# A change to a kernel

A Trainium2 kernel in Tile. Each change is traced through the code before it is run; then its result is given, and at the end why.

## The reference

~~~python
import numpy as np
def setup_inputs():
    batch, heads, seq, dim = (8, 12, 1024, 64)
    return {'Q': np.random.randn(batch, heads, seq, dim).astype(np.float32), 'K': np.random.randn(batch, heads, seq, dim).astype(np.float32), 'V': np.random.randn(batch, heads, seq, dim).astype(np.float32), 'stride': 64}
def reference(Q: np.ndarray, K: np.ndarray, V: np.ndarray, stride: int) -> np.ndarray:
    batch, heads, seq, dim = Q.shape
    scale = 1.0 / np.sqrt(dim)
    result = np.zeros_like(V)
    for i in range(seq):
        attend_positions = np.arange(0, seq, stride)
        q = Q[:, :, i:i + 1, :].copy()
        k = K[:, :, attend_positions, :].copy()
        v = V[:, :, attend_positions, :].copy()
        scores = np.einsum('bhqd,bhkd->bhqk', q, k) * scale
        weights = np.exp(scores - np.max(scores, axis=-1, keepdims=True))
        weights = weights / (np.sum(weights, axis=-1, keepdims=True) + 1e-10)
        result[:, :, i, :] = np.einsum('bhqk,bhkd->bhqd', weights, v)[:, :, 0, :]
    return result.astype(np.float32)
import numpy as _np_drawn
_drawn = setup_inputs
def setup_inputs():
    _np_drawn.random.seed(228257001)
    return _drawn()
~~~

## The kernel

This version passes the check below.

~~~python
import dataclasses
import math
from contextlib import ExitStack
import concourse.bass as bass
import concourse.tile as tile
from concourse import bass_utils, mybir
from concourse._compat import with_exitstack
FP32 = mybir.dt.float32
BF16 = mybir.dt.bfloat16
I16 = mybir.dt.int16
I32 = mybir.dt.int32
AF = mybir.ActivationFunctionType
ALU = mybir.AluOpType
def _ap_with(ap: bass.AP, new_ap, extra_offset: int = 0) -> bass.AP:
    return dataclasses.replace(
        ap, ap=[list(p) for p in new_ap], offset=ap.offset + extra_offset
    )
def _copy(nc, out: bass.AP, in_: bass.AP):
    sides = [
        mybir.BassSymbolicTensorAccessPattern(
            ap=side.ap, dtype=side.dtype, bass_ap=side,
            is_dma=True, for_custom_bir_dma=True,
        )
        for side in (in_, out)
    ]
    return nc.sync.add_instruction(
        mybir.InstDMACopy(
            name=nc.get_next_instruction_name(), engine=mybir.EngineType.SP,
            ins=sides[:1], outs=sides[1:], queue="qSPDynamicHW",
            mode="Copy",
        )
    )
class Program:
    ENGINES = ("PE", "DVE", "ACT", "POOL", "SP")
    def __init__(self, nc, tc):
        self.nc, self.tc, self.ops = nc, tc, []
        self.writer, self.readers = {}, {}
    def op(self, engine, fn, reads=(), writes=(), after=(), lane=None, gate=None, gates=(), times=1, looped=False, last=False):
        i = len(self.ops)
        deps, own = set(after), set()
        for k in reads:
            deps.add(self.writer.get(k))
            own.add(self.writer.get(k))
        for k in writes:
            deps.update(self.readers.get(k, ()))
            deps.add(self.writer.get(k))
            own.add(self.writer.get(k))
        deps.discard(None)
        for k in reads:
            self.readers.setdefault(k, []).append(i)
        for k in writes:
            self.writer[k], self.readers[k] = i, []
        self.ops.append(dict(
            engine=engine, fn=fn, lane=lane or engine, deps=deps, own=own,
            gate=gate, gates=gates, times=times, last=last, looped=looped,
        ))
        return i
    def plan(self):
        known = {e: {} for e in self.ENGINES}
        before = {e: {} for e in self.ENGINES}
        signals = set()
        carriers = {}
        for i, o in enumerate(self.ops):
            if o["gate"]:
                carriers.setdefault(o["gate"], []).extend([i] * o["times"])
        def learn(e, d):
            for k, v in self.ops[d]["done"].items():
                known[e][k] = max(known[e].get(k, -1), v)
        for i, o in enumerate(self.ops):
            e, waits, gate_waits = o["engine"], [], list(o["gates"])
            for gate, n in o["gates"]:
                assert carriers[gate][n - 1] < i, (i, gate, n)
                learn(e, carriers[gate][n - 1])
            for d in sorted(o["deps"], reverse=True):
                p = self.ops[d]
                if p["lane"] == e and (e == "PE" or d not in o["own"]):
                    continue
                if known[e].get(p["lane"], -1) >= d:
                    continue
                assert not o["looped"], ("needs more gates", i, e, d, p["lane"])
                while d is not None and self.ops[d]["gate"]:
                    later = (j for j in range(d + 1, i) if self.ops[j]["lane"] == p["lane"])
                    d = next(later, None)
                if d is None:
                    raise AssertionError(("nothing behind the gate", i, e, p["gate"]))
                else:
                    waits.append(d)
                learn(e, d)
            o["waits"], o["gates"] = waits, gate_waits
            signals.update(waits)
            done = dict(known[e])
            if o["lane"] == e:
                for k, v in before[e].items():
                    done[k] = max(done.get(k, -1), v)
                before[e] = done
            done[o["lane"]] = i
            o["done"] = done
        counts = {}
        for i, o in enumerate(self.ops):
            transfer = o["lane"] != o["engine"]
            o["step"] = 16 if transfer else int(i in signals or o["engine"] == "PE" or o["last"])
            if o["gate"]:
                assert not transfer and i not in signals, (i, o)
                o["step"] = 0
            assert o["step"] or o["gate"] or not o["looped"], (i, o)
            if o["step"]:
                counts[o["lane"]] = counts.get(o["lane"], 0) + o["step"]
            o["count"] = counts.get(o["lane"], 0)
        return counts, list(carriers)
    def emit(self, loop):
        nc = self.nc
        engines = {
            "PE": nc.tensor, "DVE": nc.vector, "ACT": nc.scalar,
            "POOL": nc.gpsimd, "SP": nc.sync,
        }
        counts, names = self.plan()
        sems = {lane: nc.alloc_semaphore(f"at_{lane}") for lane in counts}
        gates = {name: nc.alloc_semaphore(f"gate_{name}") for name in names}
        with self.tc.tile_critical(no_gpsimd_drain=True):
            for e in ("ACT", "DVE", "POOL"):
                engines[e].addr_align(128, max_nops=0)
            begun = False
            for o in self.ops:
                if o["looped"]:
                    if not begun:
                        loop(sems, gates)
                        begun = True
                    continue
                for gate, n in o["gates"]:
                    assert o["engine"] == "PE" and not begun
                    engines[o["engine"]].wait_ge(gates[gate], n)
                for d in o["waits"]:
                    p = self.ops[d]
                    engines[o["engine"]].wait_ge(sems[p["lane"]], p["count"])
                r = o["fn"]()
                if o["gate"]:
                    r.then_inc(gates[o["gate"]], o["times"])
                elif o["step"]:
                    r.then_inc(sems[o["lane"]], o["step"])
            nc.sync.wait_ge(sems["ACT"], counts["ACT"])
        stores = [(sems[lane], n) for lane, n in counts.items() if lane.startswith("out")]
        return stores, [*sems.values(), *gates.values()]
@with_exitstack
def kernel_body(
    ctx: ExitStack,
    tc: tile.TileContext,
    Q: bass.AP,
    K: bass.AP,
    V: bass.AP,
    stride: int,
    out: bass.AP,
):
    nc = tc.nc
    B, H, S, D = Q.shape
    NK = S // stride
    scale = 1.0 / math.sqrt(D)
    P = 128
    HG = 4
    NG = B * H // HG
    NC = NG // 2
    SD = S * D
    TURN = 2
    assert B * H == NG * HG and S == 1024 and D == 64 and NK == 16 and NG % TURN == 0
    BUFS = 16
    RUN = 4
    assert NG % RUN == 0 and BUFS % RUN == 0
    sb = ctx.enter_context(tc.tile_pool(name="sb", bufs=1))
    ps = ctx.enter_context(tc.tile_pool(name="ps", bufs=1, space=bass.MemoryType.PSUM))
    edge = sb.tile([P, 32], FP32, name="edge")
    quads = [sb.tile([P, RUN, 32 * D], FP32, name=f"quad{i}") for i in range(BUFS // RUN)]
    qn = [quads[i // RUN][:, i % RUN] for i in range(BUFS)]
    k_raw = sb.tile([P, NC, D], FP32, name="k_raw")
    k_bf, k_r = [sb.tile([P, NC, D], BF16, name=f"k_half{i}") for i in range(2)]
    v_raw = sb.tile([P, NC, D], FP32, name="v_raw")
    qb = [sb.tile([P, 32 * D], BF16, name=f"qb{i}") for i in range(2)]
    qt = [sb.tile([P, 32 * D], BF16, name=f"qt{i}") for i in range(2)]
    identity = sb.tile([P, P], BF16, name="identity")
    sel = sb.tile([P, 2], FP32, name="sel")
    k_t = sb.tile([P, NG + 4, 2, 4 * NK], BF16, name="k_t")
    v_all = sb.tile([P, NG + 4, 4, D], BF16, name="v_all")
    top = [sb.tile([P, 32], FP32, name=f"top{i}") for i in range(2)]
    low = sb.tile([P, 32, NK], FP32, name="low")
    ex = [sb.tile([P, 32, NK], FP32, name=f"ex{i}") for i in range(2)]
    total = [sb.tile([P, 32], FP32, name=f"total{i}") for i in range(2)]
    rec = [sb.tile([P, 32], FP32, name=f"rec{i}") for i in range(2)]
    wt_all = sb.tile([P, 2, 32, NK], BF16, name="wt_all")
    wt = [wt_all[:, i] for i in range(2)]
    wb_all = sb.tile([P, 2, 8, P], BF16, name="wb_all")
    wb = [wb_all[:, i] for i in range(2)]
    sc_ps = [ps.tile([P, 512], FP32, name=f"sc{i}") for i in range(2)]
    tp_ps = [ps.tile([P, 8, D], BF16, name=f"tp{i}") for i in range(2)]
    o_ps = ps.tile([P, 4, 512], FP32, name="o")
    prog = Program(nc, tc)
    op = prog.op
    def load(g):
        n = 32
        op("SP", lambda: _copy(
            nc, qn[g % BUFS],
            _ap_with(Q, [[HG * SD // n, n], [1, HG * SD // n]], g * HG * SD),
        ), writes=[f"qn{g % BUFS}{h}" for h in range(2)], lane=f"q{g % BUFS}")
    kv_src = [[stride * D, P], [2 * HG * SD, NC], [1, D]]
    def load_rows(name, tile_, src, lane):
        op("SP", lambda: _copy(
            nc, tile_, _ap_with(src, kv_src),
        ), writes=[name], lane=lane)
    load_rows("k_raw", k_raw, K, "k")
    load(0)
    load_rows("v_raw", v_raw, V, "v")
    for g in range(1, BUFS):
        load(g)
    op("POOL", lambda: nc.gpsimd.memset(identity, 0.0), writes=["identity"])
    op("POOL", lambda: nc.gpsimd.affine_select(
        out=identity, in_=identity, compare_op=ALU.not_equal, fill=1.0, base=0,
        pattern=[[-1, P]], channel_multiplier=1,
    ), reads=["identity"], writes=["identity"])
    op("DVE", lambda: nc.vector.memset(k_t, 0.0),
       writes=[f"k_t{c}{s}" for c in range(2) for s in range(4)])
    op("DVE", lambda: nc.vector.memset(wt_all, 0.0), writes=["wt0", "wt1"])
    op("DVE", lambda: nc.vector.memset(wb_all, 0.0),
       writes=[f"wb{i}{a}" for i in range(2) for a in range(2)])
    op("DVE", lambda: nc.vector.tensor_reduce(
        out=sel, in_=identity.rearrange("p (q h k) -> p h q k", h=2, k=NK),
        op=ALU.max, axis=mybir.AxisListType.XY,
    ), reads=["identity"], writes=["sel"])
    op("POOL", lambda: nc.gpsimd.memset(v_all, 0.0),
       writes=[f"v{c}{a}{b}{m}" for c in range(2) for a in range(2) for b in range(2) for m in range(2 - c)] + ["none"])
    def key_rows():
        op("ACT", lambda: nc.scalar.copy(k_bf, k_raw), reads=["k_raw"], writes=["k_bf"])
        op("DVE", lambda: nc.vector.transpose(
            k_r.rearrange("p n d -> p (n d)").bitcast(I32),
            k_bf.rearrange("p n d -> p (n d)").bitcast(I32),
        ), reads=["k_bf"], writes=["k_r"])
    def keys(c, h, engine):
        src, dst = 32 * (2 * c + h // 2), 32 * h
        col = NK * h
        fn = {"DVE": nc.vector.tensor_copy, "ACT": nc.scalar.copy}[engine]
        op(engine, lambda: fn(
            k_t[dst : dst + 32, c : NG : 2, :, col : col + NK],
            k_r[src : src + 32].rearrange(
                "p n (a k f) -> p a n f k", a=2, f=2
            )[:, h % 2],
        ), reads=["k_r"], writes=[f"k_t{c}{h}"])
    parts = ((slice(0, 2), slice(2, NC)), (slice(0, NC),))
    apart = []
    def values(c, a, b, m):
        src, dst, part = 32 * (2 * c + b), 32 * (2 * a + b), parts[c][m]
        op("POOL", lambda: nc.gpsimd.tensor_copy(
            out=v_all[dst : dst + 32, 3 + c + 2 * part.start : 3 + c + 2 * part.stop - 1 : 2, 2 * a + b],
            in_=v_raw[src : src + 32, part],
        ), reads=["v_raw"] + apart, writes=[f"v{c}{a}{b}{m}"])
        apart[:] = [f"v{c}{a}{b}{m}"]
    half = 16 * D
    def cast(g, shared):
        q, b = qn[g % BUFS], qb[g % 2]
        if shared:
            op("ACT", lambda: nc.scalar.copy(b[:, half:], q[:, half:]),
               reads=[f"qn{g % BUFS}1"], writes=[f"qb{g % 2}1"])
            op("POOL", lambda: nc.gpsimd.tensor_copy(out=b[:, 0:half], in_=q[:, 0:half]),
               reads=[f"qn{g % BUFS}0"], writes=[f"qb{g % 2}0"])
        else:
            op("POOL", lambda: nc.gpsimd.tensor_copy(out=b, in_=q),
               reads=[f"qn{g % BUFS}{h}" for h in range(2)] + apart,
               writes=[f"qb{g % 2}{h}" for h in range(2)])
            apart[:] = [f"qb{g % 2}0"]
    def transpose(g):
        k_in = {0: "0", 1: "1"}.get(g)
        words = qt[g % 2].bitcast(I32)
        if g >= NG:
            op("DVE", lambda: nc.vector.memset(edge[:, g - NG : g - NG + 1], 0.0), gate="turned", times=1 if g == NG else 3)
            return
        op("DVE", lambda: nc.vector.transpose(
            _ap_with(words, [words.ap[0], [1, 2], [D, 16], [2, 32]]), qb[g % 2].bitcast(I32),
        ), reads=[f"qb{g % 2}0", f"qb{g % 2}1"] + [f"k_t{k_in}{h}" for h in range(4) if k_in],
           writes=[f"qt{g % 2}"], gate="turned")
    def score_products(g, k):
        for i in range(8):
            for f in range(2):
                r = nc.tensor.matmul(
                    sc_ps[g % 2][:, 64 * i : 64 * i + 64],
                    lhsT=_ap_with(qt[g % 2], [qt[g % 2].ap[0], [2, P]], extra_offset=2 * P * i + f),
                    rhs=k_t[:, k, f], start=f == 0, stop=f == 1,
                )
        return r
    def scores(g):
        op("PE", None, reads=[f"qt{g % 2}"] + [f"k_t{g % 2}{h}" for h in range(4)],
           writes=[f"sc{g % 2}"], gates=[("turned", g + 1)], looped=True)
    def largest(g):
        s = sc_ps[g % 2].rearrange("p (t k) -> p t k", k=NK)
        m = top[g % 2]
        op("DVE", lambda: nc.vector.tensor_reduce(
            out=m, in_=s, op=ALU.max, axis=mybir.AxisListType.X,
        ), reads=[f"sc{g % 2}"], writes=[f"top{g % 2}"])
        op("DVE", lambda: nc.vector.tensor_tensor(
            out=low, in0=s, in1=m.unsqueeze(2).to_broadcast([P, 32, NK]), op=ALU.subtract,
        ), reads=[f"sc{g % 2}", f"top{g % 2}"], writes=["low"])
    def raise_(g):
        op("ACT", lambda: nc.scalar.activation(
            out=ex[g % 2], in_=low, func=AF.Exp, bias=0.0, scale=scale,
        ), reads=["low"], writes=[f"ex{g % 2}"])
    def sums(g):
        op("DVE", lambda: nc.vector.tensor_reduce(
            out=total[g % 2], in_=ex[g % 2], op=ALU.add, axis=mybir.AxisListType.X,
        ), reads=[f"ex{g % 2}"], writes=[f"total{g % 2}"])
        op("DVE", lambda: nc.vector.reciprocal(rec[g % 2], total[g % 2]),
           reads=[f"total{g % 2}"], writes=[f"rec{g % 2}"])
    def weights(g):
        op("POOL", lambda: nc.gpsimd.tensor_tensor(
            out=wt[g % 2], in0=ex[g % 2],
            in1=rec[g % 2].unsqueeze(2).to_broadcast([P, 32, NK]), op=ALU.mult,
        ), reads=[f"ex{g % 2}", f"rec{g % 2}"] + [k for k in apart if k[0] == "v"], writes=[f"wt{g % 2}"], gate="weighted", times=1 if g < NG - 1 else 3)
    def turn_products(g):
        for c in range(4):
            r = nc.tensor.transpose(
                tp_ps[g % 2][:, 2 * c : 2 * c + 2].rearrange("p a b -> p (a b)"),
                wt[g % 2][:, 8 * c : 8 * c + 8].rearrange("p t k -> p (t k)"), identity,
            )
        return r
    def turn(g):
        op("PE", None, reads=[f"wt{g % 2}", "identity"], writes=[f"tp{g % 2}"],
           gates=[("weighted", g + 1)] if g >= 0 else [], looped=True)
    def spread(g):
        for a in range(2):
            op("ACT", lambda a=a: nc.scalar.activation(
                out=wb[g % 2][:, :, 64 * a : 64 * a + 64], in_=tp_ps[g % 2],
                func=AF.Copy, scale=sel[:, a : a + 1],
            ), reads=[f"tp{g % 2}", "sel"], writes=[f"wb{g % 2}{a}"])
    def output_products(g, k, n):
        for c in range(2 * n, 2 * n + 2):
            for u in range(2):
                r = nc.tensor.matmul(
                    _ap_with(
                        o_ps, [o_ps.ap[0], [128, 2], [256, 2], [1, D]],
                        extra_offset=512 * c + D * u,
                    ),
                    lhsT=wb[g % 2][:, 2 * c + u],
                    rhs=v_all[:, k].rearrange("p s d -> p (s d)"), start=True, stop=True,
                )
        return r
    def outputs(g, n):
        op("PE", None, reads=[f"wb{g % 2}0", f"wb{g % 2}1"] + [
               f"v{g % 2}{a}{b}{int(g >= 4 and not g % 2)}" if 0 <= g < NG else "none" for a in range(2) for b in range(2)
           ], writes=[f"o{n}"], gates=[(f"free{n}", g + 1)] if g >= 0 else [], looped=True)
    def evict(g, n):
        to = qn[g % BUFS].rearrange("p (b c x d) -> p c b (x d)", b=2, c=4, d=D)
        half = slice(2 * n, 2 * n + 2)
        plain = g >= NG - 1 - 2 * n
        ready = [f"wb{(g + 1) % 2}0", f"wb{(g + 1) % 2}1"] * (n == 0)
        op("ACT", lambda: nc.scalar.copy(
            to[:, half], o_ps[:, half].rearrange("p c (b x) -> p c b x", b=2)
        ), reads=[f"o{n}"] + ready, writes=[f"qn{g % BUFS}{n}"],
           gate=None if plain else f"free{n}", last=g == NG - 1 and n == 1)
        if plain:
            free([f"qn{g % BUFS}{n}"], n)
    def free(reads, n):
        op("ACT", lambda: nc.scalar.nop(), reads=reads, gate=f"free{n}")
    def send(g):
        o = quads[g % BUFS // RUN]
        return _copy(
            nc,
            _ap_with(out, [[16 * D, P], [2 * SD, 2 * RUN], [1, 16 * D]], g * HG * SD),
            _ap_with(o, [o.ap[0], [1, 1], [1, 32 * RUN * D]]),
        )
    def store(g):
        op("SP", lambda: send(g), lane=f"out{g % BUFS // RUN}",
           reads=[f"qn{i % BUFS}{h}" for i in range(g, g + RUN) for h in range(2)])
    def idle(i):
        scores(i)
        turn(i - 2)
        for n in range(2):
            outputs(i - 3, n)
    key_rows()
    for h in range(4):
        keys(0, h, "ACT")
    cast(0, True)
    transpose(0)
    for h in range(4):
        keys(1, h, "ACT")
    cast(1, True)
    idle(0)
    largest(0)
    raise_(0)
    transpose(1)
    idle(1)
    cast(2, True)
    sums(0)
    weights(0)
    early = dict(
        cast=(0, 1, 2), transpose=(0, 1), scores=(0, 1), largest=(0,), raise_=(0,), sums=(0,),
        weights=(0,),
    )
    quadrants = [[(c, a, b, m) for a in range(2) for b in range(2)] for c, m in ((0, 0), (1, 0), (0, 1))]
    VALUES = {0: quadrants[0], 1: quadrants[1][:2], 2: quadrants[1][2:], 3: quadrants[2][:2], 4: quadrants[2][2:]}
    turns = (NG + 4) // TURN
    def queue(g):
        if g % RUN < RUN - 1 or g == NG - 1:
            return
        turn_ = g // RUN
        store(g - RUN + 1)
        if 1 <= turn_ <= NG // RUN - BUFS // RUN:
            first = BUFS + (turn_ - 1) * RUN
            for n in range(first, first + RUN):
                load(n)
    def at(i, stage, lag):
        g = i - lag
        if g in early.get(stage, ()):
            return
        if stage == "transpose" and 0 <= g < NG + 2:
            transpose(g)
        elif stage == "scores" and 0 <= g < NG + 4:
            scores(g)
        elif stage == "weights" and 0 <= g < NG:
            weights(g)
        elif stage == "turn" and 0 <= g < NG + 2:
            turn(g)
        elif stage in ("outA", "outB") and -1 <= g < NG + 1:
            outputs(g, int(stage == "outB"))
        elif stage == "spread" and 0 <= g < NG:
            spread(g)
        elif stage in ("evA", "evB") and g == -1:
            n = int(stage == "evB")
            free(["wb00", "wb01"], n)
        elif stage in ("evA", "evB") and 0 <= g < NG:
            evict(g, int(stage == "evB"))
        elif stage == "cast" and 0 <= g < NG:
            cast(g, False)
        elif stage == "values" and g in VALUES:
            for q in VALUES[g]:
                values(*q)
        elif 0 <= g < NG and stage in stages:
            stages[stage](g)
    stages = dict(sums=sums, largest=largest, raise_=raise_, queue=queue)
    ORDER = "transpose0 cast-1 values2 turn3 spread3 sums2 outA4 largest1 evA4 outB4 evB4 scores0 weights2 raise_1 queue4".split()
    for i in range(1, NG + 5):
        for step in ORDER:
            name = step.rstrip("-0123456789")
            at(i, name, int(step[len(name):]))
    def pe_stream(sems, gates):
        pe = nc.tensor
        done = sems["PE"]
        pe.sem_inc(gates["weighted"], 2)
        for n in range(2):
            pe.sem_inc(gates[f"free{n}"], 3)
        with pe.Fori(0, turns) as turn_:
            for j in range(TURN):
                i = turn_ * TURN + j
                pe.wait_ge(gates["turned"], j + 1)
                score_products(j, i).then_inc(done, 1)
                pe.wait_ge(gates["weighted"], j + 1)
                turn_products(j).then_inc(done, 1)
                for n in range(2):
                    pe.wait_ge(gates[f"free{n}"], j + 1)
                    output_products(j + 1, i, n).then_inc(done, 1)
            for name in ("turned", "weighted", "free0", "free1"):
                pe.sem_inc(gates[name], -TURN)
    pending, sems = prog.emit(pe_stream)
    with tc.tile_critical(sync_engine=mybir.EngineType.Pool, no_gpsimd_drain=True) as landed:
        for sem, n in pending:
            nc.gpsimd.wait_ge(sem, n)
        nc.clear_and_free_semaphores(sems)
    tc.no_sync_barrier()
    end = send(NG - RUN)
    tc.declare_no_dep(end.ins, landed, reason="waits for the older stores alone")
_INS = ['Q', 'K', 'V', 'stride']
_OUTS = [((8, 12, 1024, 64), 'float32')]
_NUMBERS = {'stride': 64}
def kernel(**inputs):
    import numpy as _np
    import concourse.bacc as _bacc
    import concourse.tile as _tile
    from concourse import mybir as _mybir
    from concourse.bass_utils import run_bass_kernel_spmd as _run
    nc = _bacc.Bacc("TRN2", target_bir_lowering=False, num_devices=1)
    arrays, args = {}, []
    for name in _INS:
        if name in _NUMBERS:
            args.append(_NUMBERS[name])
            continue
        a = _np.ascontiguousarray(inputs[name])
        if a.dtype.kind in "iu":
            a = a.astype(_np.int64)
        arrays[f"in_{name}_dram"] = a
        args.append(nc.dram_tensor(f"in_{name}_dram", a.shape, _mybir.dt.from_np(a.dtype), kind="ExternalInput").ap())
    for i, (shape, dtype) in enumerate(_OUTS):
        dt = _mybir.dt.from_np(_np.dtype(dtype))
        args.append(nc.dram_tensor(f"out_{i}_dram", shape, dt, kind="ExternalOutput").ap())
    with _tile.TileContext(nc) as tc:
        kernel_body(tc, *args)
    r = _run(nc, [arrays], core_ids=[0])
    got = tuple(r.results[0][f"out_{i}_dram"] for i in range(len(_OUTS)))
    return got[0]
~~~

## The check

Each version is built for the chip and then run in the instruction-level simulator with its race detector on. The run must end, and the outputs must be finite and agree with the reference within bounds. A version can fail by a data race, a semaphore race, a deadlock, NaN or inf, wrong values, a read of memory that it has not written, or a refusal by the build. The simulator fills memory that was never written with NaN and refuses most reads of bytes that still belong to an earlier tile. Tile gives a tile its slot at its first write; tiles of one tag take their slots in the order in which the code first writes them, while other ready work may be reordered; a deadlock over slots is found when the kernel is built. The race detector takes semaphore waits and drains, with what follows from them, as order. Queue order serves between TensorE's matmuls and transposes, except in the row-tile case below; on another engine it does not order a compute instruction's write after an earlier compute instruction's read, whatever the distance. It also counts as data races, when nothing orders them, two engines on one PSUM bank and 32-partition quadrant, reads included; two matmuls from different row tiles of one tiling mode into one bank and quadrant; and two Pool instructions in which different Q7 cores both read or both write the same 16 partitions, the cores being counted from each operand's start partition. A wait on an engine's compute instruction covers its earlier compute instructions. Most reads of SBUF or PSUM bytes last written under another tensor's name are refused, padding included.

## Change 1, to the kernel above

~~~diff
--- before.py
+++ after.py
@@ -222,8 +222,8 @@
         out=sel, in_=identity.rearrange("p (q h k) -> p h q k", h=2, k=NK),
         op=ALU.max, axis=mybir.AxisListType.XY,
     ), reads=["identity"], writes=["sel"])
-    op("POOL", lambda: nc.gpsimd.memset(v_all, 0.0),
-       writes=[f"v{c}{a}{b}{m}" for c in range(2) for a in range(2) for b in range(2) for m in range(2 - c)] + ["none"])
+    op("POOL", lambda: nc.gpsimd.memset(v_all.rearrange("p g s d -> p (g s d)").bitcast(FP32), 0.0),
+       writes=[f"v{c}{a}{b}{m}" for c in range(2) for a in range(2) for b in range(2) for m in range(2)] + ["none"])
     def key_rows():
         op("ACT", lambda: nc.scalar.copy(k_bf, k_raw), reads=["k_raw"], writes=["k_bf"])
         op("DVE", lambda: nc.vector.transpose(
@@ -240,15 +240,17 @@
                 "p n (a k f) -> p a n f k", a=2, f=2
             )[:, h % 2],
         ), reads=["k_r"], writes=[f"k_t{c}{h}"])
-    parts = ((slice(0, 2), slice(2, NC)), (slice(0, NC),))
+    parts = (slice(0, 2), slice(2, NC))
     apart = []
-    def values(c, a, b, m):
-        src, dst, part = 32 * (2 * c + b), 32 * (2 * a + b), parts[c][m]
-        op("POOL", lambda: nc.gpsimd.tensor_copy(
-            out=v_all[dst : dst + 32, 3 + c + 2 * part.start : 3 + c + 2 * part.stop - 1 : 2, 2 * a + b],
-            in_=v_raw[src : src + 32, part],
-        ), reads=["v_raw"] + apart, writes=[f"v{c}{a}{b}{m}"])
-        apart[:] = [f"v{c}{a}{b}{m}"]
+    def values(c, a, b, m, engine="POOL"):
+        src, dst, part = 32 * (2 * c + b), 32 * (2 * a + b), parts[m]
+        fn = {"POOL": nc.gpsimd.tensor_copy, "ACT": nc.scalar.copy}[engine]
+        op(engine, lambda: fn(
+            v_all[dst : dst + 32, 3 + c + 2 * part.start : 3 + c + 2 * part.stop - 1 : 2, 2 * a + b],
+            v_raw[src : src + 32, part],
+        ), reads=["v_raw"] + apart * (engine == "POOL"), writes=[f"v{c}{a}{b}{m}"])
+        if engine == "POOL":
+            apart[:] = [f"v{c}{a}{b}{m}"]
     half = 16 * D
     def cast(g, shared):
         q, b = qn[g % BUFS], qb[g % 2]
@@ -338,7 +340,7 @@
         return r
     def outputs(g, n):
         op("PE", None, reads=[f"wb{g % 2}0", f"wb{g % 2}1"] + [
-               f"v{g % 2}{a}{b}{int(g >= 4 and not g % 2)}" if 0 <= g < NG else "none" for a in range(2) for b in range(2)
+               f"v{g % 2}{a}{b}{int(g >= 4)}" if 0 <= g < NG else "none" for a in range(2) for b in range(2)
            ], writes=[f"o{n}"], gates=[(f"free{n}", g + 1)] if g >= 0 else [], looped=True)
     def evict(g, n):
         to = qn[g % BUFS].rearrange("p (b c x d) -> p c b (x d)", b=2, c=4, d=D)
@@ -353,16 +355,15 @@
             free([f"qn{g % BUFS}{n}"], n)
     def free(reads, n):
         op("ACT", lambda: nc.scalar.nop(), reads=reads, gate=f"free{n}")
-    def send(g):
-        o = quads[g % BUFS // RUN]
+    def send(g, n):
         return _copy(
             nc,
-            _ap_with(out, [[16 * D, P], [2 * SD, 2 * RUN], [1, 16 * D]], g * HG * SD),
-            _ap_with(o, [o.ap[0], [1, 1], [1, 32 * RUN * D]]),
+            _ap_with(out, [[16 * D, P], [2 * SD, 2 * n], [1, 16 * D]], g * HG * SD),
+            _ap_with(qn[g % BUFS], [quads[0].ap[0], [1, 1], [1, 32 * n * D]]),
         )
-    def store(g):
-        op("SP", lambda: send(g), lane=f"out{g % BUFS // RUN}",
-           reads=[f"qn{i % BUFS}{h}" for i in range(g, g + RUN) for h in range(2)])
+    def store(g, n):
+        op("SP", lambda: send(g, n), lane=f"out{g % BUFS // n}of{n}",
+           reads=[f"qn{i % BUFS}{h}" for i in range(g, g + n) for h in range(2)])
     def idle(i):
         scores(i)
         turn(i - 2)
@@ -370,11 +371,15 @@
             outputs(i - 3, n)
     key_rows()
     for h in range(4):
-        keys(0, h, "ACT")
+        keys(0, h, "DVE")
     cast(0, True)
     transpose(0)
     for h in range(4):
         keys(1, h, "ACT")
+    for c in range(2):
+        for a in range(2):
+            for b in range(2):
+                values(c, a, b, 0)
     cast(1, True)
     idle(0)
     largest(0)
@@ -388,17 +393,19 @@
         cast=(0, 1, 2), transpose=(0, 1), scores=(0, 1), largest=(0,), raise_=(0,), sums=(0,),
         weights=(0,),
     )
-    quadrants = [[(c, a, b, m) for a in range(2) for b in range(2)] for c, m in ((0, 0), (1, 0), (0, 1))]
-    VALUES = {0: quadrants[0], 1: quadrants[1][:2], 2: quadrants[1][2:], 3: quadrants[2][:2], 4: quadrants[2][2:]}
+    small, large = [[(c, a, b, m) for c in range(2) for a in range(2) for b in range(2)] for m in range(2)]
+    VALUES = {0: [(*q, "ACT") for q in large[:2]], 1: [(*q, "ACT") for q in large[2:4]]}
+    VALUES.update((i + 2, [large[4 + i]]) for i in range(4))
     turns = (NG + 4) // TURN
+    STORES = [4, 2, 2, 4, 4, 4, 2, 2]
+    assert sum(STORES) == NG
+    STORED = {sum(STORES[: i + 1]) - 1: n for i, n in enumerate(STORES)}
     def queue(g):
-        if g % RUN < RUN - 1 or g == NG - 1:
+        if g not in STORED or g == NG - 1:
             return
-        turn_ = g // RUN
-        store(g - RUN + 1)
-        if 1 <= turn_ <= NG // RUN - BUFS // RUN:
-            first = BUFS + (turn_ - 1) * RUN
-            for n in range(first, first + RUN):
+        store(g - STORED[g] + 1, STORED[g])
+        if g == NG - BUFS - 1:
+            for n in range(BUFS, NG):
                 load(n)
     def at(i, stage, lag):
         g = i - lag
@@ -429,7 +436,7 @@
         elif 0 <= g < NG and stage in stages:
             stages[stage](g)
     stages = dict(sums=sums, largest=largest, raise_=raise_, queue=queue)
-    ORDER = "transpose0 cast-1 values2 turn3 spread3 sums2 outA4 largest1 evA4 outB4 evB4 scores0 weights2 raise_1 queue4".split()
+    ORDER = "transpose0 cast-1 turn3 spread3 sums2 values2 weights2 outA4 largest1 evA4 outB4 evB4 scores0 raise_1 queue4".split()
     for i in range(1, NG + 5):
         for step in ORDER:
             name = step.rstrip("-0123456789")
@@ -458,7 +465,7 @@
             nc.gpsimd.wait_ge(sem, n)
         nc.clear_and_free_semaphores(sems)
     tc.no_sync_barrier()
-    end = send(NG - RUN)
+    end = send(NG - STORES[-1], STORES[-1])
     tc.declare_no_dep(end.ins, landed, reason="waits for the older stores alone")
 _INS = ['Q', 'K', 'V', 'stride']
 _OUTS = [((8, 12, 1024, 64), 'float32')]
~~~

### Trace

**1. The diff, by hunk** (NG=24, NC=12, BUFS=16, RUN=4).
- `memset(v_all)` goes through an FP32 view; its keys gain `v1ab1`.
- `parts` is one split for both `c`; `values` takes an engine; only POOL calls read or set `apart`.
- `outputs` reads `v{g%2}ab{int(g>=4)}`.
- `send` and `store` take a length `n`; the source starts at `qn[g%16]`; lanes are `out…of{n}`.
- `keys(0,h)` moves from ACT to DVE.
- Eight POOL `values(c,a,b,0)` go in between `keys(1,…)` and `cast(1, True)`.
- `VALUES`: four large copies on ACT (i=2,3), four on POOL (i=4..7).
- `STORES`, `STORED`, `queue`: loads 16..23 all follow `queue(7)`.
- `ORDER`: `values2 weights2` move to directly after `sums2`.
- The final store is `send(22, 2)`.

**2. The memset.** A row of `v_all` holds 28·4·64 = 7168 bf16, or 3584 fp32 words. The tensor name and the zero bytes are unchanged. The new keys only add dependencies.

**3. Indices of `values`.** The destination slot is `3 + c + 2n`, and `output_products(j + 1, i, n)` reads `v_all[:, i]` for group i−3, so g = c+2n. m=0 covers g=0..3 and m=1 covers g=4..23, which matches `int(g >= 4)`. For c=1, m=1 the slice is 8:27:2, ten slots, against `v_raw[…, 2:12]`, ten rows. For c=1, m=0 it is 4:7:2, two against two. All sixteen (c,a,b,m) copies are issued: 8 + 2 + 2 + 4.

**4. Does a looped PE op trip `"needs more gates"`?**
- `scores(0)`: `transpose(0)` reads `k_t0h`, now written on its own lane. These are in `own`, so it waits on `at_DVE`, and gate `turned` 1 carries that to PE.
- `outputs(-3)` reads `"none"`: `transpose(0)` waited on the POOL half of `cast(0)`, which comes after the memset.
- `outputs(0)` (i=4): `turn(1)` learned `weights(1)`, later on POOL than the eight small copies.
- `outputs(4)` (i=8) needs the ACT copies of i=2,3: gate `free0` 5 is `evict(3,0)` at i=7, later on ACT.
- `outputs(5)` (i=9) needs the POOL copies up to i=7: `turn(6)` learned `weights(6)` of i=8.

Every dependency is known through a gate, and the assertion stays quiet.

**5. Moved and new copies on DVE and ACT.** `keys(0,h,"DVE")` has one SBUF input, 32 partitions starting at 0 or 32, output starting at 32h, and three free dims. It reads `k_r` after an own-lane wait on the DVE transpose, and its write waits on `memset(k_t)` through `own`. The ACT `values` read `v_raw` (a wait on lane `v`) and write after the POOL memset, a tracked dependency. They write slots 7, 9, … 25 while PE reads slots below 7 until `outputs(4)`, so the bytes are disjoint.

**6. The POOL stream in the prologue.** In order: memset `identity`, `affine_select`, memset `v_all`, `cast(0)` low half, eight `values`, `cast(1)` low half, `cast(2)` low half, `weights(0)`.
- `values(0,0,0,0)`: `apart` is empty, so it waits for `v_raw` and the memset only. It has src = dst = 0, so cores 0 and 1 take partitions 0–31, the same cores as in `cast(0)`. No conflict.
- `values(0,0,1,0)` reads `apart = ["v0000"]`, an own-lane wait that also covers `cast(0)`. Each later copy waits on the one before.
- The last, `values(1,1,1,0)`, has src = 32·3 = 96 and dst = 96. Counted from the operand's start, core 0 reads and writes partitions 96–111 and core 1 takes 112–127.

**7. Does `cast(1, True)` wait for that copy?** Its POOL op is
`nc.gpsimd.tensor_copy(out=b[:, 0:half], in_=q[:, 0:half])`, `reads=[f"qn{g % BUFS}0"], writes=[f"qb{g % 2}0"]`.
Only the unshared branch has `+ apart`. `qn10` was last written by `load(1)`. `qb10` has no earlier writer or reader. The single wait is `at_q1 >= 16`, and SP issued that load with no wait on POOL, so nothing follows from it about `values(1,1,1,0)`.

This cast starts at partition 0, so core 6 reads and writes 96–111 and core 7 takes 112–127. Different cores therefore both read and both write the same 16 partitions in two adjacent Pool instructions. The Trainium skill, page "GPSIMD Engine Reference", warns that consecutive Pool instructions are no barrier between the Q7 cores and asks for a wait on the earlier one's completion where the later one reads partitions that a different core wrote.

The rule as stated in the check goes by partitions, with no mention of bytes. The `apart` chain reflects this, since it links `qb`, `v_all` and `wt` instructions that share no tensor. The first wait on `v1110` comes at `weights(0)`, two Pool instructions later. Before the change no `values` preceded a shared cast. The pair is unordered on every schedule, and it is a data race.

**8. The POOL stream in the loop.** At i=2, `cast(3, False)` reads `apart` (`v1110`) and sets `qb10`. At i=4, `cast(5)` is followed by `values(1,0,0,1)`, which waits on it, and that wait covers `weights(1)`. `weights(2)` then waits on `v1001`. i=5..7 repeat this pattern, and from i=8 every Pool op starts at partition 0. The chain holds here.

**9. `weights2` moved earlier.** It still follows `sums(i-2)` and waits on `turn(i-4)` for `wt`. `raise_(i-1)` overwrites the `ex` that `weights(i-3)` read; ACT knows of it through `spread(i-3)`, which waited on `turn(i-3)`. PE's plan order remains turn, outputs, scores, as in `pe_stream`. All waits point to earlier ops, so no cycle forms.

**10. Stores.** `STORED` = {3:4, 5:2, 7:2, 11:4, 15:4, 19:4, 21:2, 23:2}.
- Lanes: (0,4) `out0of4`, (4,2) `out2of2`, (6,2) `out3of2`, (8,4) `out2of4`, (12,4) `out3of4`, (16,4) `out0of4` to 32, (20,2) `out2of2` to 32.
- Loads 16–19 wait `out0of4 >= 16`, loads 20–21 `out2of2 >= 16`, loads 22–23 `out3of2 >= 16`. A reused lane has its first 16 awaited by SP before the second store is issued.
- The loads are planned at i=11; `cast(16)` comes at i=15.
- Source of (6,2): offset 4096 plus 4096 elements ends at the 8192-element row end. Destination: 128·1024 = 2·SD per block, 2n blocks, 4n heads.
- Gated evictions: for g ≤ 19, `raise_(g+3)` stands behind `evict(g,1)` before `queue`. For g=21, `evict(21,1)` is plain (21 ≥ 24−1−2) and signals itself.
- `send(22,2)` follows `wait_ge(sems["ACT"], counts["ACT"])`, and Pool awaits all five `out` lanes.

The stores tile groups 0..23 exactly once.

**11. Weighing.** No plan assertion or operand rule was found that stops the build. Values, stores and semaphores close. A fault remains: `values(1,1,1,0)` against the POOL half of `cast(1, True)`, met in the prologue and independent of timing. The remaining doubt is whether the detector also requires shared bytes, which the stated rule does not. The forecast is a reported data race at that cast.

Verdict before the run: it fails with a data race (chance of passing: 14 in 100).

### Result

The version failed with a data race.

~~~text
RaceCondition: Serialization hazard (Pool instruction with Q7 core 0 reading SBUF partitions 96-111 then Pool instruction with Q7 core 6 reading SBUF partitions 96-111): the earlier instruction is Pool instruction #17 and engine Pool is only synchronized with Pool instructions through #16 when the current instruction issues; two Q7 cores both reading, or both writing, the same 16 SBUF partitions at the same time can corrupt data and hang the Pool engine (seen on trn2 hardware). Make the Pool engine wait for the earlier instruction's completion before it issues the current one.
Earlier instruction:
I-166 :  PL TensorCopy wait:S[at_POOL]>=11 out=[dt.bfloat16@v_all_77_set+689344:[[7168, 32], [512, 2], [1, 64]]] in=[dt.float32@v_raw_69_set+73728:[[768, 32], [1, 128]]] 
Current instruction:
I-170 :  PL TensorCopy wait:S[at_q1]>=16 out=[dt.bfloat16@qb1_71_set:[[2048, 128], [1, 1024]]] in=[dt.float32@quad0_62_set+2048:[[8192, 128], [1, 1024]]]  update:S[at_POOL]++1
~~~

## Trying a fix

Step 7 found this fault. The earlier instruction I-166 is `values(1,1,1,0)`, Q7 core 0 on partitions 96-111; the current I-170 is the POOL half of `cast(1, True)`, core 6 there, waiting only for `at_q1` >= 16. The shared cast lacks `+ apart`.

~~~diff
--- before.py
+++ after.py
@@ -259,5 +259,5 @@
                reads=[f"qn{g % BUFS}1"], writes=[f"qb{g % 2}1"])
             op("POOL", lambda: nc.gpsimd.tensor_copy(out=b[:, 0:half], in_=q[:, 0:half]),
-               reads=[f"qn{g % BUFS}0"], writes=[f"qb{g % 2}0"])
+               reads=[f"qn{g % BUFS}0"] + apart, writes=[f"qb{g % 2}0"])
         else:
             op("POOL", lambda: nc.gpsimd.tensor_copy(out=b, in_=q),
~~~

At `cast(1, True)` the list holds `v1110`, an own-lane dependency, so Pool waits for that copy and everything before it. At `cast(0, True)` the list is empty; at `cast(2, True)` the copy is already known. The wait points backwards and depends only on loads and the memset, so no cycle forms, and the semaphore counts are planned anew. Later Pool pairs stay chained. A fault in the stores or gates that this race hid is the remaining risk. Chance of passing: 87 in 100.

The patched version passed the check.

The run confirms that the added wait orders `cast(1, True)` after `values(1,1,1,0)`, and that no later fault was hidden behind it in the simulator; the patched version was not run on a chip. The patch cures the fault. It gives up only the overlap of that cast's Pool half with the copy before it, and keeps every part of the change.

## Why change 1 failed

The check's rule decides the case: two Pool instructions in which different Q7 cores both read, or both write, the same 16 partitions need a wait or an explicit drain to order them, and no bytes need be shared. In the passing kernel the line in `cast` was safe without `apart`, because every `values` call came after the shared casts and all earlier Pool instructions started at partition 0. The message says that such a pair can corrupt data and hang Pool on trn2.

The trace in hindsight. Step 7 decided it, with the exact pair, cores and wait.

One statement there is false: "The first wait on `v1110` comes at `weights(0)`". In the failing version no op waits on that copy, and its printed instruction carries no update. `weights(0)` first waits on the reciprocal of `sums(0)`, which follows `transpose(1)` on DVE. `transpose(1)` had waited on `cast(1)`, so `plan` finds `v1110` already known.

The result settles the doubt of step 11: the pair shares no tensor and is still reported. The build succeeded, which confirms step 4. The patched version keeps the stores and `ORDER`, and its simulator pass agrees with steps 8 to 10. The trace named no second fault.

To carry over. When a Pool instruction is moved or added, count its Q7 cores from each operand's start partition. Where a different core reads, or writes, the same 16 partitions as a core of another Pool instruction does, check that a semaphore wait or an explicit drain orders the two, even where they share no tensor. Check every branch of a helper such as `cast` for the key that makes that wait.
